# A change to a kernel

A Trainium2 kernel in Tile. Each change is traced through the code before it is run; then its result is given, and at the end why.

## The inputs

From the reference program:

~~~python
D_MODEL = 1024
BATCH = 1
SEQ = 512
DEPTH = 2
N_A = DEPTH // 2
N_B = DEPTH - N_A
DIFF_HEADS = 8
DIFF_HEAD_DIM = 64
DIFF_V_DIM = 2 * DIFF_HEAD_DIM
DIFF_QK_WIDTH = DIFF_HEADS * 2 * DIFF_HEAD_DIM
DIFF_V_WIDTH = DIFF_HEADS * DIFF_V_DIM
MLA_HEADS = 8
MLA_NOPE = 128
MLA_ROPE = 64
MLA_V = 128
Q_LORA = 384
KV_LORA = 256
D_FF = 4 * D_MODEL
ROPE_THETA = 10000.0
EPS = 1e-6
SUBLN_EPS = 1e-5
Q_BLOCK = 128
kernel_name = "yoco_diffattn_mla_hybrid"
_drawn_inputs = setup_inputs
def setup_inputs(seed: int = 0) -> dict:
    key = jax.random.key(seed)
    ks = jax.random.split(key, 24)
    return {
        "x": jax.random.normal(ks[0], (BATCH, SEQ, D_MODEL), jnp.float32),
        "attn_norm_g": _g(ks[1], (DEPTH, D_MODEL)),
        "w_qkv_a": _w(ks[2], (N_A, D_MODEL, 2 * DIFF_QK_WIDTH + DIFF_V_WIDTH), D_MODEL),
        "lambda_q1": 0.1 * jax.random.normal(ks[3], (N_A, DIFF_HEAD_DIM), jnp.float32),
        "lambda_k1": 0.1 * jax.random.normal(ks[4], (N_A, DIFF_HEAD_DIM), jnp.float32),
        "lambda_q2": 0.1 * jax.random.normal(ks[5], (N_A, DIFF_HEAD_DIM), jnp.float32),
        "lambda_k2": 0.1 * jax.random.normal(ks[6], (N_A, DIFF_HEAD_DIM), jnp.float32),
        "subln_g": _g(ks[7], (N_A, DIFF_V_DIM)),
        "w_o_a": _w(ks[8], (N_A, DIFF_V_WIDTH, D_MODEL), DIFF_V_WIDTH),
        "kv_in_norm_g": _g(ks[9], (D_MODEL,)),
        "w_dkv": _w(ks[10], (D_MODEL, KV_LORA + MLA_ROPE), D_MODEL),
        "kv_norm_g": _g(ks[11], (KV_LORA,)),
        "w_ukv": _w(ks[12], (KV_LORA, MLA_HEADS * (MLA_NOPE + MLA_V)), KV_LORA),
        "w_dq": _w(ks[13], (N_B, D_MODEL, Q_LORA), D_MODEL),
        "q_norm_g": _g(ks[14], (N_B, Q_LORA)),
        "w_uq": _w(ks[15], (N_B, Q_LORA, MLA_HEADS * (MLA_NOPE + MLA_ROPE)), Q_LORA),
        "w_o_b": _w(ks[16], (N_B, MLA_HEADS * MLA_V, D_MODEL), MLA_HEADS * MLA_V),
        "mlp_norm_g": _g(ks[17], (DEPTH, D_MODEL)),
        "w_up": _w(ks[18], (DEPTH, D_MODEL, D_FF), D_MODEL),
        "w_down": _w(ks[19], (DEPTH, D_FF, D_MODEL), D_FF),
        "final_norm_g": _g(ks[20], (D_MODEL,)),
    }
def setup_inputs(seed=0):
    import zlib
    import numpy as np
    out = dict(_drawn_inputs(seed))
    spreads = {}
    factors = {'lambda_q1': 2.863,
     'lambda_q2': 8.0,
     'subln_g': 3.788,
     'kv_in_norm_g': 8.0,
     'kv_norm_g': 8.0,
     'q_norm_g': 8.0,
     'mlp_norm_g': 2.678,
     'final_norm_g': 2.941}
    for name, (base, spread) in spreads.items():
        noise = np.random.default_rng([zlib.crc32(name.encode()), seed]).standard_normal(out[name].shape)
        drawn = base * np.exp(spread * noise) if base else spread * noise
        out[name] = __import__('jax').numpy.asarray(drawn.astype(out[name].dtype))
    for name, factor in factors.items():
        out[name] = (out[name] * factor).astype(out[name].dtype)
    return out
~~~

## The kernel

This version passes the check below.

~~~python
import math
from contextlib import ExitStack
import numpy as np
import concourse.bass as bass
import concourse.tile as tile
from concourse import mybir
from concourse._compat import with_exitstack
F32 = mybir.dt.float32
F32R = mybir.dt.float32r
AF = mybir.ActivationFunctionType
ALU = mybir.AluOpType
P = 128
T = 512
NT = T // P
D = 1024
KD = D // P
DFF = 4096
NH = 8
HD = 64
EPS = 1e-6
SUBLN_EPS = 1e-5
LAMBDA_INIT = 0.8 - 0.6 * math.exp(-0.3 * 0)
SCALE_A = HD ** -0.5
SCALE_B = (128 + 64) ** -0.5
MASKED = -1e30
G_ATTN_A, G_ATTN_B, G_MLP_A, G_MLP_B, G_KVIN, G_KV, G_Q, G_SUB = 0, 8, 16, 24, 32, 40, 42, 45
G_ROWS = 46
class Engines:
    class Ordered:
        def __init__(self, owner, engine):
            self.owner, self.engine = owner, engine
        def __getattr__(self, name):
            op = getattr(self.engine, name)
            if name == "dma_start" or not self.owner.kept:
                return op
            def call(*args, **kw):
                return self.owner.tc.keep_in_program_order(op(*args, **kw))
            return call
    def __init__(self, tc):
        self.tc, self.kept = tc, False
        self.sync = tc.nc.sync
        self.vector, self.scalar, self.tensor, self.gpsimd = (
            self.Ordered(self, e) for e in (tc.nc.vector, tc.nc.scalar, tc.nc.tensor, tc.nc.gpsimd))
class Weights:
    RAW, DEPTH = 4, 3
    def __init__(self, nc, pool, size):
        self.nc, self.pool, self.size = nc, pool, size
        self.specs, self.raws, self.parts = [], [], []
        self.taken = 0
        self.eng = nc.vector
    def add(self, name, shape, loads, cols=None, outs=None, eng=None):
        self.specs.append((name, shape, loads, cols, outs, eng or self.eng))
        return len(self.specs) - 1
    def tile(self, dt, name, tag, shape, bufs):
        n = shape[1] * shape[2]
        assert n <= self.size, (name, shape)
        t = self.pool.tile([P, self.size], dt, name=name, tag=tag, bufs=bufs)
        return t[:, :n].rearrange("p (a b) -> p a b", b=shape[2])
    def load(self, upto):
        while len(self.raws) < min(upto, len(self.specs)):
            name, shape, loads, *_ = self.specs[len(self.raws)]
            raw = self.tile(F32, name + "r", "raw", shape, self.RAW)
            for to, src in loads:
                self.nc.sync.dma_start(raw[to], src)
            self.raws.append(raw)
    def prep(self, upto):
        while len(self.parts) < min(upto, len(self.specs)):
            n = len(self.parts)
            self.load(n + 1)
            name, shape, _, cols, outs, eng = self.specs[n]
            to = (P, shape[1], cols or shape[2])
            h = self.tile(F32R, name + "h", "wh", to, self.DEPTH)
            l = self.tile(F32R, name + "l", "wl", to, self.DEPTH)
            raw = self.raws[n]
            for d, v in outs or [(lambda t: t, lambda t: t)]:
                self.nc.scalar.copy(d(h), v(raw))
                eng.tensor_sub(d(l), v(raw), d(h).bitcast(F32))
            self.parts.append((h, l))
            self.raws[n] = None
            self.load(n + 1 + self.RAW)
    def get(self, n):
        assert n == self.taken, (n, self.taken, self.specs[n][0])
        self.taken += 1
        self.prep(n + 1)
        got, self.parts[n] = self.parts[n], None
        return got
    def ahead(self):
        self.prep(self.taken + 1)
class Filler:
    def __init__(self, jobs):
        self.gen = self.chain(jobs)
        self.left = sum(c for c, _ in jobs)
        self.debt = 0.0
    @staticmethod
    def chain(jobs):
        for _, job in jobs:
            yield from job()
    def pull(self, us):
        self.debt += us
        while self.debt > 0:
            c = next(self.gen, None)
            if c is None:
                self.left = self.debt = 0.0
                return
            self.debt -= c
            self.left -= c
    def drain(self):
        self.pull(1e9)
class Later:
    def __init__(self):
        self.now, self.count, self.due = 0.0, 0, []
    def add(self, us, fn):
        self.count += 1
        self.due.append((self.now + us, self.count, fn))
        self.due.sort(key=lambda d: d[:2])
    def spent(self, us):
        self.now += us
        while self.due and self.due[0][0] <= self.now:
            self.due.pop(0)[2]()
    def flush(self):
        while self.due:
            self.due.pop(0)[2]()
class Weave:
    def __init__(self):
        self.active = []
    def tick(self, share, fill):
        n = max(1, len(self.active))
        for t in list(self.active):
            if next(t, StopIteration) is StopIteration:
                self.active.remove(t)
            else:
                fill.pull(share / n)
        if not self.active:
            fill.pull(share)
    def run(self, tasks, per, fill, settle=0):
        ticks = len(tasks) * per
        n = 0
        while n < ticks or settle and self.active:
            if n % per == 0 and n < ticks:
                self.active.insert(0, tasks[n // per])
            self.tick(fill.left / max(1, ticks + settle - n), fill)
            n += 1
        fill.drain()
def side(jobs, task, every):
    fill = Filler(jobs)
    while next(task, StopIteration) is not StopIteration:
        fill.pull(every)
    fill.drain()
ALL = slice(None)
UNIT = 1152
PASS = 0.000422
SPACE = 0.7
ROPE_US = 6.5
WARM = 14
PER, LAG_P, LAG_T, LAG_O = 2, 1, 2, 2
LAG_N = (1, 1, 3, 1)
SETTLE_A, SETTLE_B = 8, 4
OP_TAGS = ("acc", "s", "acc", "s", "acc")
@with_exitstack
def trunk(ctx: ExitStack, tc: tile.TileContext, io: dict, out: bass.AP):
    nc = Engines(tc)
    PSUM = bass.MemoryType.PSUM
    const = ctx.enter_context(tc.tile_pool(name="const", bufs=1))
    wp = ctx.enter_context(tc.tile_pool(name="wp", bufs=1))
    ap = ctx.enter_context(tc.tile_pool(name="ap", bufs=1))
    ps = ctx.enter_context(tc.tile_pool(name="ps", bufs=1, space=PSUM))
    NBIG = 46
    BANKS = {"acc": 3, "s": 2, "tr": 2, "o": 1}
    def big(name, dt=F32):
        return ap.tile([P, T], dt, name=name, tag="big", bufs=NBIG)
    def small(name, n=8):
        return ap.tile([P, n], F32, name=name, tag="small", bufs=48)
    def bank(name, tag):
        return ps.tile([P, T], F32, name=name, tag=tag, bufs=BANKS[tag])
    def xs_set(name):
        t = [[ap.tile([P, 4, T], F32R, name=f"{name}{n}{m}", tag="xs", bufs=4) for m in "hl"] for n in range(2)]
        return t, [tuple(t[c // 4][m][:, c % 4, :] for m in range(2)) for c in range(KD)]
    W = Weights(nc, wp, UNIT)
    later = Later()
    def w_view(w, c0, n, k0, nk):
        return w.rearrange("(k p) m -> p k m", p=P)[:, k0:k0 + nk, c0:c0 + n]
    def w_unit(w, c0, n, k0, nk, name, **kw):
        return W.add(name, (P, nk, n), [((ALL,), w_view(w, c0, n, k0, nk))], **kw)
    def w_units(w, c0, n, name, k0=0, nk=KD, step=4):
        return [(w_unit(w, c0, n, k, min(step, k0 + nk - k), f"{name}_{k}"), k - k0, min(step, k0 + nk - k))
                for k in range(k0, k0 + nk, step)]
    def rsqrt_cols(dst, ms, eps, scale=None):
        n = ms.shape[1]
        e = small("rs_e", n)
        if scale is None:
            nc.vector.tensor_scalar_add(e, ms, eps)
        else:
            nc.vector.tensor_scalar(e, ms, scale, eps, op0=ALU.mult, op1=ALU.add)
        nc.gpsimd.tensor_tensor(dst, e, mhalf.to_broadcast([P, n]), op=ALU.pow)
    def transposes(dst, src_of, n=NT):
        for i in range(n):
            nc.tensor.transpose(dst[:, i * P:(i + 1) * P], src_of(i), ident)
    def row_wide(cols, name):
        wide = big(name + "_w")
        nc.vector.tensor_copy(wide.rearrange("p (i q) -> p i q", q=P),
                              cols.unsqueeze(2).to_broadcast([P, NT, P]))
        return wide
    def row_ps(wide, name):
        dst = bank(name + "_ps", "tr")
        transposes(dst, lambda i: wide[:, i * P:(i + 1) * P])
        return dst
    def split_into(h, l, src, scale=None):
        if scale is None:
            nc.scalar.copy(h, src)
            nc.vector.tensor_sub(l, src, h.bitcast(F32))
        else:
            nc.scalar.activation(h, src, AF.Copy, scale=scale)
            nc.vector.scalar_tensor_tensor(l, src, scale, h.bitcast(F32), op0=ALU.mult, op1=ALU.subtract)
    def split(src, name, scale=None):
        h, l = big(name + "h", F32R), big(name + "l", F32R)
        split_into(h, l, src, scale)
        return h, l
    def mm3(dst, a, b, start, stop):
        (ah, al), (bh, bl) = a, b
        nc.tensor.matmul(dst, ah, bh, start=start, stop=False)
        nc.tensor.matmul(dst, ah, bl, start=False, stop=False)
        nc.tensor.matmul(dst, al, bh, start=False, stop=stop)
        us = 3 * PASS * max(256, dst.shape[-1])
        later.spent(us)
        return us
    def sub(pair, *idx):
        return tuple(t[idx] for t in pair)
    def square_sum(src, accum, first):
        if first:
            nc.scalar.activation(accum, src, AF.Square)
        else:
            sq = big("sq")
            nc.scalar.activation(sq, src, AF.Square)
            nc.gpsimd.tensor_add(accum, accum, sq)
    def col_sums(src, dst, name):
        pair = split(src, name)
        yield
        d = bank(name + "ps", "tr")
        for i in range(NT):
            cols = slice(i * P, (i + 1) * P)
            nc.tensor.matmul(d[:, 2 * i:2 * i + 2], pair[0][:, cols], ones, start=True, stop=False)
            nc.tensor.matmul(d[:, 2 * i:2 * i + 2], pair[1][:, cols], ones, start=False, stop=True)
        nc.vector.tensor_copy(dst, d[:, 0:2 * NT:2])
    def project(units, xs, name, done, n_m=2):
        nk = sum(n for _, _, n in units)
        def job():
            dsts = [bank(f"{name}_{m}", "acc") for m in range(n_m)]
            for u, k0, n in units:
                w = W.get(u)
                for m in range(n_m):
                    for k in range(n):
                        yield mm3(dsts[m], sub(w, ALL, k, slice(m * P, (m + 1) * P)), xs[k0 + k],
                                  k0 + k == 0, k0 + k == nk - 1)
                        if m == k == 0:
                            W.ahead()
                    if k0 + n == nk:
                        done(m, dsts[m])
        return nk * n_m * 3 * PASS * T, job
    def values(units, wsel, xs, nk, rcol, got, name):
        def job(ws=None):
            if ws is None:
                ws = [(W.get(u), k0, n) for u, k0, n in units]
            for pr in range(2):
                vh, vl = big(f"{name}vh{pr}", F32R), big(f"{name}vl{pr}", F32R)
                dst = bank(f"{name}vps{pr}", "acc")
                for ii in range(2):
                    tok = slice((2 * pr + ii) * P, (2 * pr + ii + 1) * P)
                    for w, k0, n in ws:
                        for k in range(n):
                            yield mm3(dst[:, ii * 256:(ii + 1) * 256], sub(xs[k0 + k], ALL, tok),
                                      wsel(w, k), k0 + k == 0, k0 + k == nk - 1)
                for ii in range(2):
                    def part(ii=ii, dst=dst, vh=vh, vl=vl, pr=pr):
                        cols = slice(ii * 256, (ii + 1) * 256)
                        split_into(vh[:, cols], vl[:, cols], dst[:, cols], rcol[:, 2 * pr + ii:2 * pr + ii + 1])
                    later.add(ii * SPACE, part)
                got.append((vh, vl))
            W.ahead()
        return nk * NT * 3 * PASS * 256, job
    def v_of(got):
        return lambda hh: lambda j: sub(got[j // 2], ALL, slice((j % 2) * 256 + hh * P, (j % 2) * 256 + (hh + 1) * P))
    def out_proj(w, heads, h0, n, finish, name, tags=("acc",)):
        step = 2
        units = [w_unit(w, m * P, step * P, h0, n, f"{name}w{h0}{m}") for m in range(0, KD, step)]
        def job():
            for at, u in enumerate(units):
                wu = W.get(u)
                for m in range(step):
                    c = step * at + m
                    dst = bank(f"{name}{h0}{c}", tags[c % len(tags)])
                    for k in range(n):
                        yield mm3(dst, sub(wu, ALL, k, slice(m * P, (m + 1) * P)), heads[h0 + k], k == 0, k == n - 1)
                        if m == k == 0:
                            W.ahead()
                    nc.vector.tensor_add(res[:, c, :], dst, res[:, c, :])
                    if finish is not None:
                        finish(c)
        return n * KD * 3 * PASS * T, job
    HALVES = (slice(0, HD), slice(HD, P))
    def stack_q(t, name):
        got = []
        for c in range(2):
            own, other = HALVES[c], HALVES[1 - c]
            s = big(f"{name}s{c}", F32R)
            nc.scalar.copy(s[own, :], t[own, :])
            nc.vector.tensor_sub(s[other, :], t[own, :], s[own, :].bitcast(F32))
            got.append(s)
        return got
    def stack_k(t, name):
        rest = big(f"{name}l", F32R)
        got = []
        for c in range(2):
            own, other = HALVES[c], HALVES[1 - c]
            s = big(f"{name}d{c}", F32R)
            nc.scalar.copy(s[own, :], t[own, :])
            nc.vector.tensor_sub(rest[own, :], t[own, :], s[own, :].bitcast(F32))
            nc.vector.tensor_copy(s[other, :], s[own, :])
            got.append(s)
        return got, rest
    def mm2(dst, q, k, rest, c, tok, n, start):
        own = HALVES[c]
        nc.tensor.matmul(dst, q[:, tok], k[:, :n], start=start, stop=False)
        nc.tensor.matmul(dst, q[own, tok], rest[own, :n], start=False, stop=True)
        later.spent(2 * PASS * max(256, n))
    def rope(src, tabs, got, name, parts=split):
        cosr, sinr = tabs
        t, sw = big(name + "t"), big(name + "sw")
        def swap(b):
            o = (b ^ 1) * 32
            nc.scalar.copy(sw[b * 32:(b + 1) * 32, :], src[o:o + 32, :])
        def turn():
            nc.gpsimd.tensor_mul(sw, sw, sinr)
            nc.gpsimd.tensor_add(t, t, sw)
        for b in range(4):
            later.add(b * SPACE, lambda b=b: swap(b))
        later.add(SPACE, lambda: nc.vector.tensor_mul(t, src, cosr))
        later.add(4 * SPACE, turn)
        later.add(ROPE_US, lambda: got.append(parts(t, name)))
    def tables(rb, name):
        cosr, sinr = big(name + "c"), big(name + "s")
        nc.vector.tensor_mul(cosr, cos0, rb)
        nc.vector.tensor_mul(sinr, sin0, rb)
        return cosr, sinr
    def wait(ticks):
        for _ in range(ticks):
            yield
    def softmax_parts(s, i, scale, total, name):
        n = P * (i + 1)
        st = small(name + "st", 1)
        sm = big(name + "sm")
        nc.vector.tensor_tensor_reduce(
            sm[:, :n], s[:, :n], mask[:, T - n:], -scale, 3e38, ALU.add, ALU.min, st)
        nc.scalar.activation(sm[:, :n], sm[:, :n], AF.Exp, bias=st, scale=-1.0, accum_out=total)
        return sm
    class Head:
        def __init__(self, name, at, quarter, hh):
            self.name, self.at, self.quarter, self.hh = name, at, quarter, hh
            self.o = self.a = None
    def attend(hd, a, i):
        name, gq, ii = hd.name, i // 2, i % 2
        if ii == 0:
            hd.a = [ap.tile([P, 4, 2 * P], F32R, name=f"{name}at{n}{gq}", tag=f"at{n}", bufs=2) for n in "hl"]
        ath, atl = hd.a
        tr = bank(f"{name}tr{i}", "tr")
        transposes(tr, lambda j: a[:, j * P:(j + 1) * P], i + 1)
        cols = (ALL, slice(0, i + 1), slice(ii * P, (ii + 1) * P))
        src = tr[:, :(i + 1) * P].rearrange("p (j q) -> p j q", q=P)
        nc.scalar.copy(ath[cols], src)
        nc.vector.tensor_sub(atl[cols], src, ath[cols].bitcast(F32))
        if ii == 0:
            return
        yield from wait(LAG_O)
        if gq == 0:
            hd.o = bank(name + "o", "o")
        vs = hd.quarter.vs(hd.hh)
        for j in range(i + 1):
            lo = P if j == i else 0
            mm3(hd.o[:, gq * 2 * P + lo:(gq + 1) * 2 * P], vs(j), (ath[:, j, lo:], atl[:, j, lo:]), j == 0, j == i)
    def task_a(hd, i, heads):
        name, n, tok = hd.name, P * (i + 1), slice(i * P, (i + 1) * P)
        q, k = hd.quarter.qs[hd.hh], hd.quarter.ks[hd.hh]
        tot = small(name + "tot", 2)
        got = []
        for c in range(2):
            s = bank(f"{name}s{i}{c}", "s")
            mm2(s[:, :n], q[c], k[0][c], k[1], c, tok, n, True)
            got.append(softmax_parts(s, i, SCALE_A, tot[:, c:c + 1], f"{name}{i}{c}"))
        yield from wait(LAG_P)
        p0, p1 = got
        rc = small(name + "rc", 2)
        nc.vector.reciprocal(rc, tot)
        nc.vector.tensor_scalar(p1[:, :n], p1[:, :n], rc[:, 1:2], nlam, op0=ALU.mult, op1=ALU.mult)
        nc.vector.scalar_tensor_tensor(p0[:, :n], p0[:, :n], rc[:, 0:1], p1[:, :n], op0=ALU.mult, op1=ALU.add)
        yield from wait(LAG_T)
        yield from attend(hd, p0, i)
        if i < NT - 1:
            return
        yield from wait(LAG_N[0])
        osb = big(name + "osb")
        nc.scalar.copy(osb, hd.o)
        yield from wait(LAG_N[1])
        otok = bank(name + "otok", "tr")
        transposes(otok, lambda j: osb[:, j * P:(j + 1) * P])
        ss, r = small(name + "ss", 4), small(name + "r", 4)
        junk = big(name + "junk")
        for j in range(NT):
            cols = slice(j * P, (j + 1) * P)
            nc.scalar.activation(junk[:, cols], otok[:, cols], AF.Square, accum_out=ss[:, j:j + 1])
        rsqrt_cols(r, ss, SUBLN_EPS, 1.0 / P)
        yield from wait(LAG_N[2])
        wide = row_wide(r, name + "rb")
        yield from wait(LAG_N[3])
        rbo = row_ps(wide, name + "rb")
        nc.vector.scalar_tensor_tensor(osb, osb, gsub, rbo, op0=ALU.mult, op1=ALU.mult)
        heads[hd.at] = split(osb, name + "on")
    def task_b(hd, i, heads):
        name, n, tok = hd.name, P * (i + 1), slice(i * P, (i + 1) * P)
        qt = hd.quarter
        s = bank(f"{name}s{i}", "s")
        mm3(s[:, :n], sub(qt.qs[hd.hh], ALL, tok), sub(qt.ks[hd.hh], ALL, slice(0, n)), True, False)
        mm2(s[:, :n], qt.qr[0][hd.hh], *krs[0], hd.hh, tok, n, False)
        tot, rcp = small(name + "tot", 1), small(name + "rc", 1)
        p = softmax_parts(s, i, SCALE_B, tot, f"{name}{i}")
        yield from wait(LAG_P)
        nc.vector.reciprocal(rcp, tot)
        nc.vector.tensor_scalar_mul(p[:, :n], p[:, :n], rcp)
        yield from wait(LAG_T)
        yield from attend(hd, p, i)
        if i == NT - 1:
            yield from wait(LAG_N[0])
            heads[hd.at] = split(hd.o, name + "on")
    w_qkv = io["w_qkv_a"].rearrange("o d m -> (o d) m")
    w_oa = io["w_o_a"].rearrange("o d m -> (o d) m")
    w_dkv, w_ukv = io["w_dkv"], io["w_ukv"]
    w_dq = io["w_dq"].rearrange("o d m -> (o d) m")
    w_uq = io["w_uq"].rearrange("o d m -> (o d) m")
    w_ob = io["w_o_b"].rearrange("o d m -> (o d) m")
    class Quarter:
        def __init__(self):
            self.qs, self.ks, self.v = [], [], []
            self.vs = v_of(self.v)
            self.qr = []
    xs_a, xs_m0, xs_q, xs_kv, xs_m1 = [], [], [], [], []
    rt, heads_a, heads_b = [], [None] * NH, [None] * NH
    r0 = small("r0", 4)
    def qkv_jobs(qt, v_first):
        q = Quarter()
        def v_job():
            return values(w_units(w_qkv, 2 * D + 256 * qt, 256, f"wv{qt}"), lambda w, k: sub(w, ALL, k),
                          xs_a, KD, r0, q.v, f"va{qt}")
        jobs = [v_job()] if v_first else []
        if v_first:
            for u in range(2):
                W.specs[u] = W.specs[u][:-1] + (nc.gpsimd if u == 1 else nc.vector,)
        for at, nm, got, parts in ((0, "q", q.qs, stack_q), (D, "k", q.ks, stack_k)):
            jobs.append(project(w_units(w_qkv, at + 256 * qt, 256, f"w{nm}{qt}"), xs_a, f"{nm}{qt}",
                                lambda m, dst, nm=nm, got=got, parts=parts: rope(dst, rt, got, f"{nm}{qt}{m}", parts)))
        if not v_first:
            jobs.append(v_job())
        return q, jobs
    def split_for(xm, gi, ssq):
        def finish(c):
            split_into(*xm[c], res[:, c, :], g(gi + c))
            square_sum(res[:, c, :], ssq[0], c == 0)
        return finish
    ssq_m0, ssq_b, ssq_m1 = [], [], []
    W.eng = nc.gpsimd
    quarters_a, fill_a = [], []
    q, first_a = qkv_jobs(0, True)
    quarters_a.append(q)
    for qt in range(3):
        q, js = qkv_jobs(qt + 1, False)
        quarters_a.append(q)
        fill_a.append(js)
    fill_a.append([out_proj(w_oa, heads_a, 0, 4, None, "oa")])
    W.eng = nc.vector
    last_a = [out_proj(w_oa, heads_a, 4, 4, split_for(xs_m0, G_MLP_A, ssq_m0), "oa", OP_TAGS)]
    r2b = []
    def hidden(w_up, xs, half, hid, name):
        def done(m, dst):
            a = big(name + "a")
            nc.scalar.activation(a, dst, AF.Relu)
            nc.vector.tensor_mul(a, dst, a)
            hid.append(split(a, name + "h"))
        return [project(w_units(w_up, half * 2048 + mp * 256, 256, f"{name}u{half}{mp}"), xs, f"{name}u{half}{mp}", done)
                for mp in range(8)]
    def down_features(w_dn, hid, half, finish, name):
        def done(mp, m, dst):
            c = 2 * mp + m
            t = big(name + "t")
            nc.vector.tensor_mul(t, dst, r2b[0])
            (nc.gpsimd if half == 0 else nc.vector).tensor_add(res[:, c, :], res[:, c, :], t)
            if finish is not None:
                finish(c)
        return [project(w_units(w_dn, mp * 256, 256, f"{name}d{half}{mp}", k0=16 * half, nk=16), hid, f"{name}d{half}{mp}",
                        lambda m, dst, mp=mp: done(mp, m, dst)) for mp in range(4)]
    def finish_b(c):
        split_into(*xs_q[c], res[:, c, :], g(G_ATTN_B + c))
        xs_kv.append(split(res[:, c, :], f"xkv{c}", g(G_KVIN + c)))
        square_sum(res[:, c, :], ssq_b[0], c == 0)
    hid0 = [[], []]
    up0, down0 = [None, None], [None, None]
    for half in range(2):
        up0[half] = hidden(io["w_up"][0], xs_m0, half, hid0[half], "m0")
        down0[half] = down_features(io["w_down"][0], hid0[half], half, finish_b if half else None, "m0")
    us, cs = [], []
    ssq_u, ssq_c = [], []
    krs, kr_raw, tkq = [], [], {}
    def u_done(m, dst):
        us.append(split(dst, f"u{m}", g(G_Q + m)))
        square_sum(dst, ssq_u[0], m == 0)
    def c_done(m, dst):
        cs.append(split(dst, f"c{m}", g(G_KV + m)))
        square_sum(dst, ssq_c[0], m == 0)
    dq = project(w_units(w_dq, 0, 384, "wdq", step=3), xs_q, "dq", u_done, n_m=3)
    dkv = project(w_units(w_dkv, 0, 256, "wdkv"), xs_kv, "dkv", c_done)
    twice = [(lambda t, b=b: t[:, :, b * HD:(b + 1) * HD], lambda t: t) for b in range(2)]
    kr_u = w_unit(w_dkv, 256, HD, 0, KD, "wkr", cols=P, outs=twice)
    krj = project([(kr_u, 0, KD)], xs_kv, "kr", lambda m, dst: rope(dst, tkq["k"], krs, "kr"), n_m=1)
    def kvq_jobs(qt):
        q = Quarter()
        def pairs(w, k, at):
            return sub(w, ALL, k, slice(at, at + P))
        def heads_mul(kind, units, sel, xin, nk, got, nm):
            def job():
                w = W.get(units)
                for hh in range(2):
                    dst = bank(f"{nm}{qt}{hh}", "acc")
                    for k in range(nk):
                        yield mm3(dst, pairs(w, k, sel(hh)), xin[k], k == 0, k == nk - 1)
                    if hh == 0:
                        W.ahead()
                    t = big(nm + "t")
                    nc.vector.tensor_mul(t, dst, tkq[kind])
                    got.append(split(t, f"{nm}{qt}{hh}"))
                if kind == "rq":
                    dst = bank(f"qr{qt}", "acc")
                    for k in range(nk):
                        yield mm3(dst, pairs(w, k, 2 * P), xin[k], k == 0, k == nk - 1)
                    rope(dst, tkq["q"], q.qr, f"qr{qt}", stack_q)
                else:
                    w4 = tuple(t.rearrange("p k (h m) -> p k h m", h=2) for t in w)
                    _, v = values(None, lambda w, k: sub(w, ALL, k, ALL, slice(P, 2 * P)), xin, nk, tkq["rc"], q.v, f"vb{qt}")
                    yield from v([(w4, 0, nk)])
            return (2 * nk + (nk if kind == "rq" else nk * 2)) * 3 * PASS * T, job
        outs = [
            (lambda t: t[:, :, 0:2 * P].rearrange("p k (h m) -> p k h m", h=2),
             lambda t: t.rearrange("p k (h m) -> p k h m", h=2)[:, :, :, 0:P]),
            (lambda t: t[:, :, 2 * P:3 * P].rearrange("p k (h m) -> p k h m", h=2),
             lambda t: t.rearrange("p k (h m) -> p k h m", h=2)[:, :, :, P:P + HD]),
        ]
        uq = w_unit(w_uq, 384 * qt, 384, 0, 3, f"wuq{qt}", outs=outs)
        ukv = w_unit(w_ukv, 512 * qt, 512, 0, 2, f"wukv{qt}")
        return q, [heads_mul("rq", uq, lambda hh: hh * P, us, 3, q.qs, "qn"),
                   heads_mul("rc_b", ukv, lambda hh: hh * 2 * P, cs, 2, q.ks, "kn")]
    W.eng = nc.gpsimd
    quarters_b, fill_b = [], []
    q, first_b = kvq_jobs(0)
    quarters_b.append(q)
    for qt in range(3):
        q, js = kvq_jobs(qt + 1)
        quarters_b.append(q)
        fill_b.append(js)
    fill_b.append([out_proj(w_ob, heads_b, 0, 4, None, "ob")])
    W.eng = nc.vector
    last_b = [out_proj(w_ob, heads_b, 4, 4, split_for(xs_m1, G_MLP_B, ssq_m1), "ob", OP_TAGS)]
    hid1 = [[], []]
    r2c = small("r2c", 4)
    rtok = []
    fss = const.tile([P, NT, 2], F32, name="fss")
    fr = const.tile([P, NT], F32, name="fr")
    out_d = out.rearrange("o (i p) d -> (o i) p d", p=P)
    def down_tokens(w_dn, hid, half, fc, last):
        units = [(w_unit(w_dn, fc * T, T, 16 * half + k, 2, f"m1d{half}{fc}_{k}"), k) for k in range(0, 16, 2)]
        tags = ("s", "s", "tr", "tr") if (half + fc) % 2 else ("acc", "acc", "acc", "o")
        late = 2 if last else 0
        def job():
            dsts = [bank(f"m1d{half}{fc}{i}", t) for i, t in enumerate(tags)]
            def mul(i, w, k):
                for kk in range(2):
                    yield mm3(dsts[i], sub(hid[k + kk], ALL, slice(i * P, (i + 1) * P)), sub(w, ALL, kk),
                              k + kk == 0, k + kk == 15)
            for u, k in units[:8 - late]:
                w = W.get(u)
                for i in range(NT):
                    yield from mul(i, w, k)
                    if i == 1:
                        W.ahead()
                    if k == 14:
                        token_done(i, dsts[i], half, fc)
            ws = [(W.get(u), k) for u, k in units[8 - late:]]
            for i in range(NT if late else 0):
                for w, k in ws:
                    yield from mul(i, w, k)
                token_done(i, dsts[i], half, fc)
        return 16 * NT * 3 * PASS * T, job
    def token_done(i, dst, half, fc):
        t = rtok[i][fc]
        nc.vector.scalar_tensor_tensor(t, dst, r2c[:, i:i + 1], t, op0=ALU.mult, op1=ALU.add)
        if half == 0:
            return
        junk = big("fjunk")
        nc.scalar.activation(junk, t, AF.Square, accum_out=fss[:, i, fc:fc + 1])
        if fc == 0:
            nc.gpsimd.tensor_mul(t, t, gfin[:, :T])
            return
        s = small("fs", 1)
        f = fr[:, i:i + 1]
        nc.vector.tensor_add(s, fss[:, i, 0:1], fss[:, i, 1:2])
        rsqrt_cols(f, s, EPS, 1.0 / D)
        o0 = rtok[i][0]
        nc.scalar.activation(o0, o0, AF.Copy, scale=f)
        nc.scalar.dma_start(out_d[i][:, :T], o0)
        nc.vector.scalar_tensor_tensor(t, t, f, gfin[:, T:], op0=ALU.mult, op1=ALU.mult)
        nc.sync.dma_start(out_d[i][:, T:], t)
    up1, down1 = [None, None], [None, None]
    for half in range(2):
        up1[half] = hidden(io["w_up"][1], xs_m1, half, hid1[half], "m1")
        down1[half] = [down_tokens(io["w_down"][1], hid1[half], half, fc, half == 1 and fc == 1) for fc in range(2)]
    x_d = io["x"].rearrange("o (i p) d -> (o i) p d", p=P)
    xt = [[big(f"xt{i}{n}") for n in range(2)] for i in range(NT)]
    def load_x(i, eng):
        for n in range(2):
            eng.dma_start(xt[i][n], x_d[i][:, n * T:(n + 1) * T])
    ident = const.tile([P, P], F32, name="ident")
    gcol = const.tile([P, G_ROWS], F32, name="gcol")
    cos0 = const.tile([P, T], F32, name="cos0")
    sin0 = const.tile([P, T], F32, name="sin0")
    mask = const.tile([P, T], F32, name="mask")
    lam4 = const.tile([P, 4, HD], F32, name="lam4")
    gfin = const.tile([P, D], F32, name="gfin")
    def gain_rows(to, *names):
        at = 0
        for name, n in names:
            src = io[name]
            if len(src.shape) == 2:
                src = src.rearrange("l d -> (l d)")
            nc.sync.dma_start(to[at:at + n, :], src.rearrange("(r p) -> r p", p=P))
            at += n
    def gain_cols(rows, n, at):
        gps = bank(f"gps{at}", "o")
        nc.tensor.transpose(gps[:, :n], rows, ident[:n, :n])
        nc.scalar.copy(gcol[:, at:at + n], gps[:, :n])
    def g(i):
        return gcol[:, i:i + 1]
    grow_attn = const.tile([16, P], F32, name="grow_attn")
    grow_rest = const.tile([G_ROWS - 16, P], F32, name="grow_rest")
    load_x(0, nc.sync)
    nc.scalar.dma_start(ident, io["c_ident"])
    gain_rows(grow_attn, ("attn_norm_g", 16))
    W.load(2)
    for i in range(1, NT):
        load_x(i, nc.sync)
    W.load(4)
    gain_rows(grow_rest, ("mlp_norm_g", 16), ("kv_in_norm_g", 8), ("kv_norm_g", 2), ("q_norm_g", 3), ("subln_g", 1))
    nc.sync.dma_start(cos0, io["c_cos"])
    nc.sync.dma_start(sin0, io["c_sin"])
    nc.sync.dma_start(mask, io["c_mask"])
    for n, name in enumerate(("lambda_q1", "lambda_k1", "lambda_q2", "lambda_k2")):
        nc.sync.dma_start(lam4[:, n, :], io[name].broadcast_to([P, HD]))
    nc.sync.dma_start(gfin, io["final_norm_g"].rearrange("(o d) -> o d", o=1).broadcast_to([P, D]))
    mhalf = const.tile([P, 1], F32, name="mhalf")
    nc.kept = True
    nc.vector.memset(mhalf, -0.5)
    ones = const.tile([P, 2], F32R, name="ones")
    nc.vector.memset(ones.bitcast(F32), 1.0)
    idle = big("idle", F32R)
    nc.vector.memset(idle.bitcast(F32), 0.0)
    warm = bank("warm", "s")
    for _ in range(WARM):
        nc.tensor.matmul(warm, idle[:, :P], idle, start=True, stop=True)
    lexp = const.tile([P, 2], F32, name="lexp")
    nc.scalar.activation(lexp[:, 0:1], mhalf, AF.Exp)
    if True:
        gain_cols(grow_attn, 16, G_ATTN_A)
    res = const.tile([P, KD, T], F32, name="res")
    xa, pairs_a = xs_set("xa")
    xs_a += pairs_a
    ss0 = small("ss0", 8)
    def turn_x(i):
        tok = slice(i * P, (i + 1) * P)
        for n in range(2):
            tr = bank(f"xT{i}{n}", "tr")
            transposes(tr, lambda c: xt[i][n][:, c * P:(c + 1) * P])
            tr4 = tr.rearrange("p (c q) -> p c q", q=P)
            x32 = big(f"x32{i}{n}")
            x4 = x32.rearrange("p (c q) -> p c q", q=P)
            nc.vector.tensor_mul(x4, tr4, gcol[:, G_ATTN_A + 4 * n:G_ATTN_A + 4 * n + 4].unsqueeze(2).to_broadcast([P, 4, P]))
            if n:
                nc.scalar.copy(res[:, 4 * n:4 * n + 4, tok], tr4)
            else:
                nc.vector.tensor_copy(res[:, 4 * n:4 * n + 4, tok], tr4)
            h, l = xa[n]
            nc.scalar.copy(h[:, :, tok], x4)
            (nc.gpsimd if n else nc.vector).tensor_sub(l[:, :, tok], x4, h[:, :, tok].bitcast(F32))
    def sum_x(i):
        junk = big(f"junk{i}")
        for n in range(2):
            nc.scalar.activation(junk, xt[i][n], AF.Square, accum_out=ss0[:, 2 * i + n:2 * i + n + 1])
        if i % 2:
            ms = small("ms0", 2)
            nc.vector.tensor_add(ms, ss0[:, 2 * i - 2:2 * i + 2:2], ss0[:, 2 * i - 1:2 * i + 2:2])
            rsqrt_cols(r0[:, i - 1:i + 1], ms, EPS, 1.0 / D)
    fill = Filler(first_a)
    v_tile = first_a[0][0] / NT
    turn_x(0)
    W.prep(1)
    turn_x(1)
    W.prep(2)
    sum_x(0)
    fill.pull(v_tile)
    turn_x(2)
    sum_x(1)
    fill.pull(v_tile)
    turn_x(3)
    sum_x(2)
    fill.pull(v_tile)
    sum_x(3)
    gain_cols(grow_rest, G_ROWS - 16, 16)
    wide = row_wide(r0, "rb0")
    lprod = const.tile([P, 2, HD], F32, name="lprod")
    lsum = const.tile([P, 2], F32, name="lsum")
    nc.vector.tensor_mul(lprod, lam4[:, 0::2, :], lam4[:, 1::2, :])
    nc.vector.reduce_sum(lsum, lprod, axis=mybir.AxisListType.X)
    nc.scalar.activation(lexp, lsum, AF.Exp)
    nlam = const.tile([P, 1], F32, name="nlam")
    nc.vector.tensor_sub(nlam, lexp[:, 1:2], lexp[:, 0:1])
    nc.vector.tensor_scalar_add(nlam, nlam, -LAMBDA_INIT)
    gsub = const.tile([P, 1], F32, name="gsub")
    nc.vector.tensor_scalar_mul(gsub, g(G_SUB), 1.0 - LAMBDA_INIT)
    fill.pull(v_tile)
    nc.kept = False
    rt += tables(row_ps(wide, "rb0"), "ta")
    fill.drain()
    weave = Weave()
    for qt in range(4):
        tasks = [task_a(hd, i, heads_a)
                 for hd in (Head(f"a{qt}{hh}", 2 * qt + hh, quarters_a[qt], hh) for hh in range(2)) for i in range(NT)]
        fill = Filler(fill_a[qt])
        if qt == 0:
            fill.pull(5.0)
        later.flush()
        weave.run(tasks, PER, fill, SETTLE_A if qt == 3 else 0)
    _, pairs_m = xs_set("xm")
    xs_m0 += pairs_m
    ssq_m0.append(big("ssq_m0"))
    Filler(last_a).drain()
    def mlp_scale(ssq, r2, name):
        ssc, r = small(name + "ssc", 4), small(name + "r", 4)
        yield from col_sums(ssq, ssc, name + "cs")
        rsqrt_cols(r, ssc, EPS, 1.0 / D)
        nc.vector.tensor_mul(r2, r, r)
        yield
    def scale0():
        yield
        r2 = small("m0r2", 4)
        yield from mlp_scale(ssq_m0[0], r2, "m0")
        w = row_wide(r2, "m0rb")
        yield
        t = big("m0r2b")
        nc.scalar.copy(t, row_ps(w, "m0rb"))
        r2b.append(t)
    side(up0[0], scale0(), 10.0)
    Filler(down0[0] + up0[1]).drain()
    _, pairs_q = xs_set("xq")
    xs_q += pairs_q
    ssq_b.append(big("ssq_b"))
    Filler(down0[1]).drain()
    rB, r2B = small("rB", 4), small("r2B", 4)
    ssq_u.append(big("ssq_u"))
    ssq_c.append(big("ssq_c"))
    def scale_b():
        s = small("bssc", 4)
        yield from col_sums(ssq_b[0], s, "csb")
        rsqrt_cols(rB, s, EPS, 1.0 / D)
        nc.vector.tensor_mul(r2B, rB, rB)
        w = row_wide(rB, "rbB")
        yield
        tkq["k"] = tables(row_ps(w, "rbB"), "tk")
    def latent_scale(ssq, n, name):
        s, r = small(name + "s", 4), small(name + "r", 4)
        yield from col_sums(ssq, s, name + "cs")
        nc.vector.tensor_mul(s, s, r2B)
        rsqrt_cols(r, s, EPS, 1.0 / n)
        nc.vector.tensor_mul(r, r, rB)
        w = row_wide(r, name + "rb")
        yield
        t = big(name + "rbs")
        nc.scalar.copy(t, row_ps(w, name + "rb"))
        return r, t
    def scale_u():
        _, tkq["rq"] = yield from latent_scale(ssq_u[0], 384, "lq")
        yield
        tkq["q"] = tables(tkq["rq"], "tq")
    def scale_c():
        tkq["rc"], tkq["rc_b"] = yield from latent_scale(ssq_c[0], 256, "lc")
    def stages(gen, *at):
        for us in at:
            later.add(us, lambda: next(gen, None))
    stages(scale_b(), 5.0, 8.5, 12.0)
    stages(scale_u(), 20.5, 23.5, 27.0, 28.5)
    stages(scale_c(), 28.0, 31.0, 34.5)
    Filler([dq, dkv, krj] + first_b).drain()
    for qt in range(4):
        tasks = [task_b(hd, i, heads_b)
                 for hd in (Head(f"b{qt}{hh}", 2 * qt + hh, quarters_b[qt], hh) for hh in range(2)) for i in range(NT)]
        fill = Filler(fill_b[qt])
        if qt == 0:
            fill.pull(3.0)
        later.flush()
        weave.run(tasks, PER, fill, SETTLE_B if qt == 3 else 0)
    _, pairs_m = xs_set("xn")
    xs_m1 += pairs_m
    ssq_m1.append(big("ssq_m1"))
    Filler(last_b).drain()
    def scale1():
        yield
        yield from mlp_scale(ssq_m1[0], r2c, "m1")
        for i in range(NT):
            rtok.append([big(f"rt{i}{n}") for n in range(2)])
            for n in range(2):
                tr = bank(f"rT{i}{n}", "tr")
                transposes(tr, lambda c: res[:, 4 * n + c, i * P:(i + 1) * P])
                nc.scalar.copy(rtok[i][n], tr)
                yield
    side(up1[0], scale1(), 4.0)
    Filler(down1[0] + up1[1] + down1[1]).drain()
_INS = [
    "x", "attn_norm_g", "w_qkv_a", "lambda_q1", "lambda_k1", "lambda_q2", "lambda_k2", "subln_g", "w_o_a",
    "kv_in_norm_g", "w_dkv", "kv_norm_g", "w_ukv", "w_dq", "q_norm_g", "w_uq", "w_o_b",
    "mlp_norm_g", "w_up", "w_down", "final_norm_g",
]
def _constants():
    f = np.float32
    pos = np.arange(T, dtype=f)
    inv = (f(10000.0) ** (-np.arange(0, HD, 2, dtype=f) / f(HD))).astype(f)
    ang = (pos[:, None] * inv[None, :]).astype(f)
    cos, sin = np.cos(ang).astype(f).T, np.sin(ang).astype(f).T
    mask = np.zeros((P, T), f)
    mask[:, T - P:] = np.where(np.arange(P)[None, :] <= np.arange(P)[:, None], f(0), f(MASKED))
    return {
        "c_ident": np.eye(P, dtype=f),
        "c_cos": np.ascontiguousarray(np.concatenate([cos] * 4)),
        "c_sin": np.ascontiguousarray(np.concatenate([-sin, sin] * 2)),
        "c_mask": mask,
    }
def kernel(**inputs):
    import concourse.bacc as bacc
    from concourse.bass_utils import run_bass_kernel_spmd
    nc = bacc.Bacc("TRN2", target_bir_lowering=False, num_devices=1, dynamic_dma_scratch_size=1024)
    arrays, io = {}, {}
    given = {n: np.ascontiguousarray(inputs[n]) for n in _INS}
    given.update(_constants())
    for name, a in given.items():
        arrays[f"in_{name}"] = a
        io[name] = nc.dram_tensor(f"in_{name}", a.shape, mybir.dt.from_np(a.dtype), kind="ExternalInput").ap()
    out = nc.dram_tensor("out", (1, T, D), F32, kind="ExternalOutput").ap()
    with tile.TileContext(nc) as tc:
        trunk(tc, io, out)
    r = run_bass_kernel_spmd(nc, [arrays], core_ids=[0])
    return r.results[0]["out"]
~~~

## The check

Each version is built for the chip and then run in the instruction-level simulator with its race detector on. The run must end, and the outputs must be finite and agree with the reference within bounds. A version can fail by a data race, a semaphore race, a deadlock, NaN or inf, wrong values, a read of memory that it has not written, or a refusal by the build. The simulator fills memory that was never written with NaN and refuses most reads of bytes that still belong to an earlier tile. Tile gives a tile its slot at its first write; tiles of one tag take their slots in the order in which the code first writes them, while other ready work may be reordered; a deadlock over slots is found when the kernel is built.

## Change 1, to the kernel above

~~~diff
--- before.py
+++ after.py
@@ -151,7 +151,7 @@
 PASS = 0.000422
 SPACE = 0.7
 ROPE_US = 6.5
-WARM = 14
+WARM = 9
 PER, LAG_P, LAG_T, LAG_O = 2, 1, 2, 2
 LAG_N = (1, 1, 3, 1)
 SETTLE_A, SETTLE_B = 8, 4
@@ -679,20 +679,23 @@
     ss0 = small("ss0", 8)
     def turn_x(i):
         tok = slice(i * P, (i + 1) * P)
+        trs = [bank(f"xT{i}{n}", "tr") for n in range(2)]
         for n in range(2):
-            tr = bank(f"xT{i}{n}", "tr")
-            transposes(tr, lambda c: xt[i][n][:, c * P:(c + 1) * P])
-            tr4 = tr.rearrange("p (c q) -> p c q", q=P)
-            x32 = big(f"x32{i}{n}")
-            x4 = x32.rearrange("p (c q) -> p c q", q=P)
-            nc.vector.tensor_mul(x4, tr4, gcol[:, G_ATTN_A + 4 * n:G_ATTN_A + 4 * n + 4].unsqueeze(2).to_broadcast([P, 4, P]))
-            if n:
-                nc.scalar.copy(res[:, 4 * n:4 * n + 4, tok], tr4)
-            else:
-                nc.vector.tensor_copy(res[:, 4 * n:4 * n + 4, tok], tr4)
+            transposes(trs[n], lambda c: xt[i][n][:, c * P:(c + 1) * P])
+        yield
+        tr4 = [t.rearrange("p (c q) -> p c q", q=P) for t in trs]
+        x4 = [big(f"x32{i}{n}").rearrange("p (c q) -> p c q", q=P) for n in range(2)]
+        for n in range(2):
+            gains = gcol[:, G_ATTN_A + 4 * n:G_ATTN_A + 4 * n + 4]
+            nc.vector.tensor_mul(x4[n], tr4[n], gains.unsqueeze(2).to_broadcast([P, 4, P]))
+        nc.vector.tensor_copy(res[:, 0:4, tok], tr4[0])
+        for n in range(2):
+            nc.scalar.copy(xa[n][0][:, :, tok], x4[n])
+        nc.scalar.copy(res[:, 4:8, tok], tr4[1])
+        for n, eng in enumerate((nc.vector, nc.gpsimd)):
             h, l = xa[n]
-            nc.scalar.copy(h[:, :, tok], x4)
-            (nc.gpsimd if n else nc.vector).tensor_sub(l[:, :, tok], x4, h[:, :, tok].bitcast(F32))
+            eng.tensor_sub(l[:, :, tok], x4[n], h[:, :, tok].bitcast(F32))
+        yield
     def sum_x(i):
         junk = big(f"junk{i}")
         for n in range(2):
@@ -703,16 +706,17 @@
             rsqrt_cols(r0[:, i - 1:i + 1], ms, EPS, 1.0 / D)
     fill = Filler(first_a)
     v_tile = first_a[0][0] / NT
-    turn_x(0)
-    W.prep(1)
-    turn_x(1)
+    turns = [turn_x(i) for i in range(NT)]
+    next(turns[0])
+    next(turns[0])
+    next(turns[1])
     W.prep(2)
-    sum_x(0)
-    fill.pull(v_tile)
-    turn_x(2)
-    sum_x(1)
-    fill.pull(v_tile)
-    turn_x(3)
+    next(turns[1])
+    for i in range(NT - 2):
+        fill.pull(v_tile)
+        next(turns[i + 2])
+        sum_x(i)
+        next(turns[i + 2])
     sum_x(2)
     fill.pull(v_tile)
     sum_x(3)
~~~

### Trace

1. The diff, in order.
 - `WARM = 14` becomes 9: fewer matmuls into the bank `warm`, tag "s".
 - `turn_x` becomes a generator. Both "tr" banks are named at once, eight transposes run, then a yield. The second part writes `x32` (tag "big"), `res`, `xa` h and l, then yields.
 - The `res` copies and the h copies are reordered on Vector and Scalar.
 - The driver calls `next` on four generators, with `W.prep(2)`, `fill.pull(v_tile)` and `sum_x` placed between the halves.

2. WARM. The loop writes `warm` with `start=True, stop=True` each trip, and nothing reads it. Trips 0 to 8 overwrite the same 512 columns. `idle` is set to zero by `nc.vector.memset(idle.bitcast(F32), 0.0)` before them. The count is used nowhere else, so no value depends on it.

3. Do all generator halves run? There are two yields, so the first `next` runs the transposes and the second runs the evacuation up to the final yield. turns[0] gets two calls. turns[1] gets one, then `W.prep(2)`, then one. The loop has i = 0, 1: turns[2] gets two around `sum_x(0)`, and turns[3] two around `sum_x(1)`. All eight halves run, and no `next` reaches StopIteration. `sum_x(2)` and `sum_x(3)` follow, so each of the four is called once.

4. Closures. The lambda `lambda c: xt[i][n][:, ...]` reads `n` and is called inside `transposes` at once, within the loop iteration. `i` is the generator's argument. `tok` is local to the generator. `eng` in the last loop is `nc.vector` for n = 0 and `nc.gpsimd` for n = 1; both are Ordered wrappers. `xa` and `res` are bound before `turn_x` first runs.

5. "tr" slots: BANKS gives 2. turn 0 takes both at its transposes, and its second half reads both: Vector `tensor_mul` twice, Vector copy of tr4[0], Scalar copy of tr4[1]. turn 1's transposes are then issued after those reads and wait for the releases. Could another "tr" tile come between the halves of a turn? `fill.pull` runs values jobs, which use `bank(..., "acc")`; `W.prep` uses wp tiles; `sum_x` uses "big" and "small". For turns 2 and 3 the pull precedes the first half, and only `sum_x` stands between. No third "tr" tile is first written while two are held with their readers still to be issued, so there is no slot cycle there.

6. Program order: `kept` is True, so compute instructions are held in program order on each engine. Does a cross-engine cycle arise? In turn 1, PE: transposes; then `W.prep(2)` adds Scalar copies and GpSimd/Vector subtracts on weight tiles; then evacuation. `W.prep(2)` prepares specs 0 and 1: wh and wl have DEPTH 3, raw 4, so both fit. `load(n + 1 + RAW)` after n = 0 asks for 5 raws; raw 4 reuses slot 0, whose readers were just issued. After n = 1, raw 5 reuses slot 1 in the same way. The sync queue's wait is met by Scalar and the spec's engine, whose waits lead back to DMAs issued earlier. The weight DMAs 0 to 3 were issued by `W.load(4)`, and nothing in them depends on compute.

7. Pulls: does the V job read tokens before they are written? `v_tile = first_a[0][0] / NT` = one token tile's cost. The job's total is nk*NT*3*PASS*256, with 8 mm3 per token tile. `mm3` returns 3*PASS*max(256, 256), so one pull is 8 products, subject to rounding. `pull` loops while debt > 0; floating residue could pull one extra product, that is the first product of the next token tile.
 - Trip i = 0: pull covers token tile 0, perhaps with one of tile 1. Turns 0 and 1 are complete, so xa tokens 0 to 255 are issued.
 - Trip i = 1: cumulative 16, perhaps 17. Tokens 2 are needed by product 17; turn 2's second half ended in trip 0. Written.
 - Pull after `sum_x(2)`: 24 or 25; turn 3's second half ended in trip 1. Written.
 The margin is a full tile in each case.

8. V's scale `r0`: the split after a pair is put off by `later.add`, fired by `later.spent`. When are these parts traced against r0's writer? For pr = 0 the parts are added when the generator resumes after product 16, thus on product 17's `next`: the part ii = 0 with delay 0 fires at the next `spent`, which is inside product 17's own mm3. If rounding makes trip i = 1 pull 17, that part is traced in the second pull, before `sum_x(1)`, which is what writes `r0[:, 0:2]`. Previously the second pull came after `sum_x(1)`. So rounding decides this.

9. The arithmetic of the debt. Let c = 3*PASS*256, and total = `nk * NT * 3 * PASS * 256`, evaluated as ((32*3)*PASS)*256 = fl(96*PASS)*256. The step returns `us = 3 * PASS * max(256, ...)` = fl(3*PASS)*256. 96 = 3*32, so fl(96*PASS) = 32*fl(3*PASS) exactly, by power-of-two scaling. Thus total/4 = 8c exactly. In the first pull, debt 8c less c repeatedly gives 7c, 6c, 5c: rounding may enter at 7c. If fl(8c-c) = 7c rounded, then 6c from it may be off by an ulp, and so on. Subtracting down: x7 = 7c+e, e at most half an ulp of the [4c, 8c) range. Can the residue at the end be positive? The later subtractions land in smaller binades and are exact, so e persists: after 8, the residue is e or an accumulation of e terms from 7c, 6c and 5c.

10. The sign of e depends on the low bits of c's significand. 3*0.000422 = 0.001266; c = 0.324096, significand 1.296384. Then 7c = 2.268672 and 8c = 2.592768: the binade is [2, 4), where the ulp is 8 units of c's ulp. 5c = 1.62048 and 6c = 1.944576 lie in [1, 2), ulp 4 units. The sign follows from the low bits of fl(0.001266), which are not easily had by hand. A zero, negative or positive residue are all possible. With a negative residue, debt stays ≤ 0 at exactly 8 products and is carried forward. A positive one makes the first pull take 9, with later pulls starting near -c.

11. With 17 products by trip 1, the part would be traced reading `r0` columns 0 and 1 before any write: a read of memory never written, NaN or refusal. With 16, the part comes in the third pull's product 17, after `sum_x(1)`. In the older text the pull order held `sum_x(1)` before the second pull, so any residue was harmless there, and it offers no evidence on the sign.

12. PE ordering and "acc": pull 1 takes bank v_ps0, pull 3 v_ps1; three slots, no wait. `big` slots: the x32 and junk tiles all have issued readers. Engines are legal: Vector and Scalar read PSUM, while GpSimd takes only SBUF x4 and h.

13. Forecast. All slots and token ranges close; the riskiest access is the deferred split's read of `r0[:, 0:1]`, closed by `sum_x(1)` only if the second pull stops at 16 products. That hangs on a rounding residue whose sign is not settled by hand. The even split of 8 products per pull is the evident design, and a residue of zero or below leaves it intact, so a pass is somewhat more likely, with an unwritten read as the alternative.

Verdict before the run: it passes the check (chance of passing: 66 in 100).

### Result

The version read memory that it had not written, or went out of bounds.

~~~text
RuntimeError: Attempt to read data for sbuf tensor r0_67 (id: 6) accessed memory that's uninitialized
~~~

## Trying a fix

Steps 8 and 11 found this: the message's `r0_67` is the tile `r0`, which the first deferred value split reads before `sum_x(1)` writes it. The repair must trace `sum_x(1)` ahead of the second pull, whatever the rounding; a pull after `sum_x(i)` still keeps the halves of `turn_x` apart.

~~~diff
--- before.py
+++ after.py
@@ -714,7 +714,7 @@
     next(turns[1])
     for i in range(NT - 2):
-        fill.pull(v_tile)
         next(turns[i + 2])
         sum_x(i)
+        fill.pull(v_tile)
         next(turns[i + 2])
     sum_x(2)
~~~

Even a seventeenth product in the second pull now finds `r0[:, 0:2]` written, and its token tile 2 was finished in the previous trip. The pull now runs while both "tr" banks are held, but it takes only "acc" banks and at most two more of the 46 "big" slots, so no slot cycle arises. Columns 2 and 3 are read only after product 32, behind `sum_x(3)`. A pass is likely; an unseen ordering fault is the remaining risk. Chance of passing: 91 in 100.

The patched version passed the check.

The run confirms that tracing `sum_x(i)` before the pull cures the fault; it was not run on a chip. Both `turn_x` halves stay apart, but the pulled products are now traced between them. Moving `sum_x(i)` to the loop's top would also trace the write before the pull. The forecast's "read only after product 32" is false: `row_wide(r0, "rb0")` reads all four columns before the last pull, behind `sum_x(3)`.

## Why change 1 failed

The rule comes from the code: a pull made with `while self.debt > 0` may take one product beyond its budget, so whatever that product fires needs its inputs traced before the pull. In the earlier kernel `sum_x(1)` stood ahead of the second pull, which protected this read. A chip would be harmed too (not run): with no write before the read, the V rows of tokens 0 to 127 would be scaled by leftover SBUF bytes.

The trace in hindsight. Steps 8 and 11 named the read (step 11 adds column 1, though only the part for column 0 fires at product 17; the other, due after 0.7, fires at product 19, in the third pull), but step 10 dropped the rounding: "not easily had by hand". The bits follow from `PASS = 0.000422`: 0.000422 × 2^64 rounds to 7784525999105431, and three times that divided by 4 rounds to 5838394499329073, which is 1 modulo 8.

Step 9's "The later subtractions land in smaller binades and are exact" is false. The results near 4c, 3c and 2c round too, since the subtrahend is odd; only the last two of the first pull's first eight are exact. The excess grows 1, 2, 3, 4, 5, 6 and stays positive, so the first pull makes 9 products. The second has plus 14 left after seven more and makes 8, which reaches 17. Step 10 also leaves 4c out of the binade [1, 2).

Step 13 then let "the evident design" stand in for the count. Step 12 had already assumed that count: the second value bank is taken at product 17, in the second pull and not the third. Its sentence that the x32 and junk tiles all have issued readers is false for `junk`, which is written and never read; this is harmless. Step 6 has a harmless slip: `W.load(2)` issued weight DMAs 0 and 1, and `W.load(4)` only 2 and 3.

To carry over. When a change moves a producer past a budgeted pull that ends exactly on a work boundary, work the float residue through the loop, or trace the producer before the pull; a single positive unit traces the next product and any deferred reader it triggers.
